# A change to a kernel

A Trainium2 kernel in raw Bass. Each change is traced through the code before it is run; then its result is given, and at the end why.

## The inputs

From the reference program:

~~~python
D_MODEL = 1024
BATCH = 1
SEQ = 256
DEPTH = 2
PLE_DIM = 256
D_FF = 2752
M_HEADS = 4
M_HEAD_DIM = 256
M_WIDTH = M_HEADS * M_HEAD_DIM
M_CHUNK = 64
CONV_K = 4
A_Q_HEADS = 16
A_KV_HEADS = 4
A_HEAD_DIM = 64
A_GROUP = A_Q_HEADS // A_KV_HEADS
A_WIDTH = A_Q_HEADS * A_HEAD_DIM
A_KV_WIDTH = A_KV_HEADS * A_HEAD_DIM
WINDOW = 128
A_BLOCK = 128
EPS = 1e-6
N_IN = 4 * M_WIDTH + 2 * M_HEADS + A_WIDTH + 2 * A_KV_WIDTH + 2 * D_MODEL
D_MIX = D_MODEL
A_DIM = D_MIX // 4
A_GROUPS = 4
A_CHUNK = 128
B_HEAD_DIM = 128
B_DIM = D_MIX // 2
B_HEADS = B_DIM // B_HEAD_DIM
B_CONV = 4
B_CHUNK = 64
C_HEAD_DIM = 64
C_DIM = D_MIX - A_DIM - B_DIM
C_HEADS = C_DIM // C_HEAD_DIM
C_CONFIGS = ((128, 1), (512, 4), (2048, 16))
C_QBLOCK = 128
ROPE_THETA = 10000.0
IN_SIZES = (A_DIM, A_DIM, 3 * B_DIM, B_DIM, B_HEADS, B_HEADS, C_DIM, C_DIM, C_DIM)
D_IN = sum(IN_SIZES)
D_FF_2 = ((8 * D_MODEL // 3 + 127) // 128) * 128
N_EXPERTS = 8
TOP_K = 2
N_DENSE = (DEPTH + 1) // 2
def setup_inputs(seed=0):
    out = dict(first_inputs(seed))
    for name, value in second_inputs(seed + 1).items():
        if name != "x":
            out[name + "_2"] = value
    return out
def setup_inputs(seed=0):
    import zlib
    import numpy as np
    out = dict(_drawn_inputs(seed))
    spreads = {}
    factors = {'ffn1_norm': 2.697,
     'm_conv_b': 8.0,
     'm_igate_b': 46.714,
     'm_out_norm': 3.387,
     'a_q_norm': 8.0,
     'a_k_norm': 6.312,
     'a_sinks': 31.293,
     'ple_norm': 4.234,
     'a_ln_g_2': 26.464,
     'a_ln_b_2': 25.271,
     'a_bs_2': 22.019,
     'b_norm_g_2': 7.558}
    for name, (base, spread) in spreads.items():
        noise = np.random.default_rng([zlib.crc32(name.encode()), seed]).standard_normal(out[name].shape)
        drawn = base * np.exp(spread * noise) if base else spread * noise
        out[name] = __import__('jax').numpy.asarray(drawn.astype(out[name].dtype))
    for name, factor in factors.items():
        out[name] = (out[name] * factor).astype(out[name].dtype)
    return out
~~~

## The kernel

This version passes the check below. Parts that the changes do not touch are left out, as marked.

~~~python
from contextlib import ExitStack, contextmanager
import numpy as np
import concourse.bass as bass
from concourse import mybir
F32 = mybir.dt.float32
F32R = mybir.dt.float32r
U32 = mybir.dt.uint32
ALU = mybir.AluOpType
ACT = mybir.ActivationFunctionType
AX = mybir.AxisListType
P = 128
T = 256
D = 1024
KT = D // P
LAYERS = 2
# ... lines 16 to 18 left out
ALPHA = float((2.0 * LAYERS) ** 0.25)
SLAB = 2048
RAW = 3
SPLIT = 3
WIDE = 256
CHUNKS = 11
# ... lines 25 to 29 left out
EXPERTS = 8
def ffn_stream(parts):
    chunks = [(g, u, d, at, c) for g, u, d, at in parts for c in range(CHUNKS)]
    out = []
    for i, (g, u, d, at, c) in enumerate(chunks):
        out += [((g, u), at, "gu", (c, 0)), ((g, u), at, "gu", (c, 1))]
        if i:
            _, _, d0, at0, c0 = chunks[i - 1]
            out.append((d0, at0, "rows", 2 * P * c0))
    _, _, d0, at0, c0 = chunks[-1]
    return out + [(d0, at0, "rows", 2 * P * c0)]
# ... lines 41 to 58 left out
def layer2_stream(l):
    s = cols("w_in_2", (l,), QKV1, 6)
    for first in (AV1, AU1, CQ1, CK1, CV1, Z1, Z1 + WIDE):
        s += cols("w_in_2", (l,), first, 1)
# ... lines 63 to 71 stand in the diff
        for name, w in (("m_conv_w", 64), ("m_conv_b", 16), ("m_out_norm", 8), ("a_q_norm", 1),
                        ("a_k_norm", 1), ("a_sinks", 16), ("m_igate_b", 1), ("m_fgate_b", 1),
# ... lines 74 to 97 left out
    one = np.zeros((P, N_CONST), np.float32)
# ... lines 99 to 134 left out
class Count:
    def __init__(self, eng, slabs):
        self.eng, self.slabs = eng, slabs
        self.n = {}
        self.block = 0
    def get(self, key):
        return self.n.get(key, 0)
    def add(self, key, k=1):
        self.n[key] = self.get(key) + k
        return self.n[key]
    def at(self, name, value):
        assert value > 0, name
        return value
    def next(self, name, k=1):
        return self.at(name, self.add(("seen", name), k))
    def one(self, name):
        self.add(("made", name))
        return 1
    def own(self, name):
        return self.at(name, self.get(("made", name)))
    def slab(self):
        return self.add("slab") - 1
    def due(self, m):
        out = []
        while self.get("conv") <= min(m, self.slabs - 1):
            out.append(self.add("conv") - 1)
        return out
    def align(self):
        for who in ("act_unit", "dve_unit"):
            if self.get(who) % 2:
                self.add(who)
SEMS = """slab_in0 slab_in1 slab_in2 hi_done lo_done slab_used setup_in setup_done p_in
row_in0 row_in1 var_ready dev_ready sw_in sw_hi sw_ready acc_full g_full t_full u_ready x_hi h_hi ss_ready rinv_ready pr_ready sp_ready ple_mul
act_step dve_step act_full dve_full act_free dve_free
sq_ready std_ready std_taken x2_ready resid sil_ready h_mul h_ready
gate_abs gate_ln rows_ready conv_done qk_ready sqa_ready an_ready
# ... lines 171 to 180 stand in the diff
        def sb(name, width, dt=F32):
            return ctx.enter_context(nc.sbuf_tensor(name, [P, width], dt))
        def ps(name, banks):
            return ctx.enter_context(nc.psum_tensor(name, [P, banks, 512], F32))
        S = {name: ctx.enter_context(nc.semaphore(name)) for name in SEMS}
# ... lines 186 to 189 left out
        U = sb("U", 2 * D)
        x2 = sb("x2", 2 * KT * T, F32R)
        x2m = sb("x2m", 2 * KT * T, F32R)
# ... lines 193 to 198 left out
        ones = sb("ones", T)
# ... lines 200 to 203 left out
        acc = ps("acc", 4)
        actb = ps("actb", 2)
        dveb = ps("dveb", 2)
# ... lines 207 to 209 left out
        ht3 = ht[:, :].rearrange("p (b d) -> p b d", b=2)
        u3 = U[:, :].rearrange("p (b d) -> p b d", b=2)
        gain3 = gain[:, :].rearrange("p (s d) -> p s d", s=2)
        x2v = x2[:, :].rearrange("p (s k t) -> p s k t", s=2, k=KT)
        x2mv = x2m[:, :].rearrange("p (s k t) -> p s k t", s=2, k=KT)
        h2v = x2m[:, 0:2048].rearrange("p (b s k t) -> p b s k t", b=2, s=2, k=2)
        psv = x2m[:, 2048:3072].rearrange("p (s k t) -> p s k t", s=2, k=2)
        ss, rinv_t, mv_t, st_t, dev = nrm[:, 0:2], nrm[:, 2:4], nrm[:, 4:8], nrm[:, 8:32], nrm[:, 32:34]
        def piece(t3, b, dh):
            return t3[:, b, dh * 512:(dh + 1) * 512]
        def asf(ap):
            return ap.bitcast(F32)
        def c1(name, rows=P, first=0, width=None):
            o, w = CONST[name]
            return con[0:rows, o + first:o + first + (width or w)]
# ... lines 225 to 228 left out
        def cut(width, at=None):
            o = off[0] if at is None else at
            if at is None:
                off[0] += width
            assert o + width <= MIXW, (o, width)
            return mix[:, o:o + width]
# ... lines 235 to 272 left out
        X = cut(8 * P, at=12672)
# ... lines 274 to 281 left out
        comb = cut(96, at=17840)
# ... lines 283 to 289 left out
        OT, silz = U[:, 0:1024], U[:, 1024:2048]
        sqo = MT
# ... lines 292 to 297 stand in the diff
        def t2(name, first=0, width=None):
            o, w = CONST2[name]
            return tab[:, o + first:o + first + (width or w)]
# ... lines 301 to 303 left out
        block = ctx.enter_context(nc.Block())
        @block.sync
        def _(sp):
            sp.dma_start(ht3, x_t).then_inc(S["setup_in"], 16)
            sp.dma_start(par[:, :], params).then_inc(S["setup_in"], 16)
            sp.dma_start(con[:, :], const).then_inc(S["setup_in"], 16)
            raw3 = raw[:, :].rearrange("p (r f) -> p r f", r=RAW)
            for r in range(RAW):
                sp.dma_start(raw3[:, r, :], stream[r]).then_inc(S[f"slab_in{r}"], 16)
# ... lines 313 to 324 stand in the diff
        @block.gpsimd
        def _(pool):
            nc.gpsimd.memset(ones[:, :], 1.0)
            nc.gpsimd.memset(eps[:, 0:1], EPS)
            nc.gpsimd.memset(eps[:, 1:2], EPS_LN).then_inc(S["setup_done"], 1)
        @block.tensor
        def _(pe):
            c = Count(pe, n_slabs)
            owner = {}
            def mm(out, lhs, rhs, start, stop):
                return pe.matmul(out, lhs, rhs, start=start, stop=stop, skip_group_check=True)
            def mm3(out, lh, ll, rh, rl, start, stop):
                mm(out, lh, rh, start, False)
                mm(out, lh, rl, False, False)
                return mm(out, ll, rh, False, stop)
            def unit(who, freed_by):
                k = c.get(who + "_unit")
                c.add(who + "_unit")
                if (who, k % 2) in owner:
                    name, v = owner[who, k % 2]
                    pe.wait_ge(S[name], c.at(name, v))
                owner[who, k % 2] = (freed_by, c.add(("frees", freed_by)))
                return bank_of[who][:, k % 2, :]
            def slab():
                n = c.slab()
                pe.wait_ge(S["lo_done"], c.at("lo_done", n + 1))
                s = n % SPLIT
                return wh[:, s * SLAB:(s + 1) * SLAB], wl[:, s * SLAB:(s + 1) * SLAB]
# ... lines 353 to 375 left out
            def by_tokens(bank, x, k, b, w, first, width, start, stop):
                h, l = w
                xh, xl = x[:, 0, k, b * P:(b + 1) * P], x[:, 1, k, b * P:(b + 1) * P]
                mm(bank, xh, h[:, first:first + width], start, False)
                mm(bank, xh, l[:, first:first + width], False, False)
                return mm(bank, xl, h[:, first:first + width], False, stop)
# ... lines 382 to 403 left out
            def ffn(chunks):
                c.align()
                def gate_up(k):
                    w = [slab(), None]
                    for b in range(2):
                        bank = unit("act", "h_mul")
                        for i in range(KT):
                            if k == 0 and i % 4 == 0:
                                pe.wait_ge(S["x2_ready"], c.next("x2_ready"))
                            if b == 0 and i == 4:
                                w[1] = slab()
                            m = by_tokens(bank, x2v, i, b, w[i // 4], i % 4 * 512, 512, i == 0, i == KT - 1)
                            if b == 1 and i == 3:
                                m.then_inc(S["slab_used"], 1)
                        m.then_inc(S["slab_used" if b else "g_full"], 1)
                def turn(k):
                    bank = unit("dve", "h_ready")
                    for b in range(2):
                        pe.wait_ge(S["h_mul"], c.next("h_mul"))
                        o = (k % 2) * 512 + b * T
                        for f in range(2):
                            m = pe.transpose(bank[:, f * T + b * P:f * T + (b + 1) * P],
                                             HF[c.block][:, o + f * P:o + (f + 1) * P], c1("ident"))
                    m.then_inc(S["t_full"], 1)
                def down(k):
                    pe.wait_ge(S["h_ready"], c.next("h_ready"))
                    row_tiles(h2v[:, k % 2], 0, k == 0, k == chunks - 1)
                for k in range(chunks):
                    gate_up(k)
                    if k:
# ... lines 434 to 439 stand in the diff
                for k in range(KT):
                    o = k * GATES
                    m = mm3(bank[0:GATES, 0:T], swh[:, o:o + GATES], swl[:, o:o + GATES], x2v[:, 0, k, :], x2v[:, 1, k, :],
                            k == 0, k == KT - 1)
                m.then_inc(S["dve_full"], 1)
# ... lines 445 to 587 left out
            def layer2(l):
# ... lines 589 to 705 left out
                pe.wait_ge(S["yp_ready"], c.next("yp_ready", 3))
                c.add(("frees", "yp_ready"), 2)
                pe.wait_ge(S["ha_ready"], c.at("ha_ready", 8 * layers1 + 2 * (l + 1)))
                for j in range(4):
                    row_tiles(x2mv, 2 * j, j == 0, j == 3)
# ... lines 711 to 717 stand in the diff
            def route():
                pe.wait_ge(S["sw_ready"], c.next("sw_ready"))
                pe.wait_ge(S["x2_ready"], c.at("x2_ready", c.get(("seen", "x2_ready")) + 4))
                bank = unit("dve", "top_logits")
                for b in range(2):
# ... lines 723 to 728 stand in the diff
                layer1(l)
            turn_tokens(ht3)
            if layers2:
                pe.wait_ge(S["tab_in"], 16)
            for l in range(layers2):
                c.block = 1
                layer2(l)
        @block.scalar
        def _(act):
            c = Count(act, n_slabs)
            go = nc.scalar.activation
            def ahead(to):
                for m in c.due(to):
                    r, d = m % RAW, m % SPLIT
                    act.wait_ge(S[f"slab_in{r}"], c.at(f"slab_in{r}", 16 * (m // RAW + 1)))
                    if m >= SPLIT:
                        act.wait_ge(S["slab_used"], c.at("slab_used", m - SPLIT + 1))
                    go(wh[:, d * SLAB:(d + 1) * SLAB], raw[:, r * SLAB:(r + 1) * SLAB],
                       ACT.Copy).then_inc(S["hi_done"], c.one("hi_done"))
            def slab():
                n = c.slab()
                ahead(n + 2)
                return n
# ... lines 752 to 760 left out
            def x_hi(b):
# ... lines 762 to 771 left out
                   accum_out=ss[:, b:b + 1]).then_inc(S["ss_ready"], c.one("ss_ready"))
            def roots(b, n):
                act.wait_ge(S["ss_ready"], c.own("ss_ready"))
                go(dev[:, b:b + n], ss[:, b:b + n], ACT.Sqrt, bias=eps[:, 0:1]).then_inc(S["dev_ready"], c.one("dev_ready"))
            def deviations():
                for b in range(2):
                    act.wait_ge(S["var_ready"], c.next("var_ready"))
                    go(dev[:, b:b + 1], mv_t[:, 2 * b + 1:2 * b + 2], ACT.Sqrt,
                       bias=eps[:, 1:2]).then_inc(S["dev_ready"], c.one("dev_ready"))
            def bank_in(full=None):
                k = c.get("act_unit")
                c.add("act_unit")
                if full is None:
                    act.wait_ge(S["act_full"], c.next("act_full"))
                else:
                    act.wait_ge(S["slab_used"], c.at("slab_used", full + 1))
                return actb[:, k % 2, :]
# ... lines 789 to 796 left out
            def ffn(chunks, scaled, beside=None):
# ... lines 798 to 800 left out
                made = c.get(("seen", "h_mul"))
                for k in range(chunks):
# ... lines 803 to 817 left out
                    act.wait_ge(S["t_full"], c.next("t_full"))
                    go(h2v[:, k % 2, 0], dveb[:, k % 2, :].rearrange("p (f t) -> p f t", f=2),
                       ACT.Copy).then_inc(S["h_hi"], c.one("h_hi"))
                    if k:
                        ahead(n + 5)
                    if beside is not None:
# ... lines 824 to 829 stand in the diff
            def heads_in(dst, tokens=False):
                n = slab()
# ... lines 832 to 958 left out
            def layer2(l):
# ... lines 960 to 1018 left out
                for i in range(2 + 2):
                    if i < 2:
                        nk = i + 1
                        sc = scb2[:, i * 1024:i * 1024 + 4 * nk * P].rearrange("p (h k) -> p h k", h=4)
                        st = small2[:, (i % 2) * 32:(i % 2 + 1) * 32]
# ... lines 1024 to 1035 left out
                load_gain()
                load_gain()
# ... lines 1038 to 1044 stand in the diff
                    c.align()
                    deviations()
# ... lines 1047 to 1050 left out
            def conv_out(j):
                go(QKC[c.block][:, j * 512:(j + 1) * 512], CACC[c.block][:, (j % 2) * 512:(j % 2 + 1) * 512], ACT.Silu).then_inc(S["qk_ready"], c.one("qk_ready"))
# ... lines 1053 to 1061 left out
            if layers2:
                act.dma_start(tab, const2).then_inc(S["tab_in"], 16)
                act.dma_start(gmw, gmlp_w[0]).then_inc(S["gmlp_in"], 16)
                act.wait_ge(S["tab_in"], 16)
                act.wait_ge(S["gmlp_in"], 16)
            for l in range(layers2):
                c.block = 1
                layer2(l)
        @block.vector
        def _(dve):
            c = Count(dve, n_slabs)
            V = nc.vector
            TT, STT, TS = V.tensor_tensor, V.scalar_tensor_tensor, V.tensor_scalar
            def ahead(to):
                for m in c.due(to):
                    r, d = m % RAW * SLAB, m % SPLIT * SLAB
                    dve.wait_ge(S["hi_done"], c.at("hi_done", m + 1))
                    TT(wl[:, d:d + SLAB], raw[:, r:r + SLAB], asf(wh[:, d:d + SLAB]),
                       ALU.subtract).then_inc(S["lo_done"], c.one("lo_done"))
            def slab():
                n = c.slab()
                ahead(n + 2)
                return n
            def bank_in(full=None):
                k = c.get("dve_unit")
                c.add("dve_unit")
                if full is None:
                    dve.wait_ge(S["dve_full"], c.next("dve_full"))
                else:
                    dve.wait_ge(S["slab_used"], c.at("slab_used", full + 1))
                return dveb[:, k % 2, :]
# ... lines 1093 to 1097 left out
                V.tensor_copy(hi, src).then_inc(S["dve_step"], c.one("dve_step"))
# ... lines 1099 to 1104 left out
            def gain_row():
                row = c.add("row") - 1
                dve.wait_ge(S[f"row_in{row % 2}"], 16 * (row // 2 + 1))
                return gain3[:, row % 2, :]
# ... lines 1109 to 1155 left out
            def layer_norm(turned=True):
# ... lines 1157 to 1159 left out
                for b in range(2):
# ... lines 1161 to 1163 left out
                    st, mv = st_t[:, 12 * b:12 * b + 12], mv_t[:, 2 * b:2 * b + 2]
# ... lines 1165 to 1185 left out
            def ffn(chunks, up_scale, beside=None):
                c.align()
                ahead(c.get("slab") + 2)
                for k in range(chunks):
                    n = c.get("slab")
                    for b in range(2):
                        dve.wait_ge(S["sil_ready"], c.next("sil_ready"))
                        o = (k % 2) * 512 + b * T
                        STT(HF[c.block][:, o:o + T], actb[:, b, T:2 * T], up_scale(k, b), SIL[c.block][:, o:o + T],
                            ALU.mult, ALU.mult).then_inc(S["h_mul"], c.one("h_mul"))
                        ahead(n + 3 + b)
                    c.add("slab", 3 if k else 2)
                    dve.wait_ge(S["h_hi"], c.next("h_hi"))
                    TT(h2v[:, k % 2, 1], dveb[:, k % 2, :].rearrange("p (f t) -> p f t", f=2),
                       asf(h2v[:, k % 2, 0]), ALU.subtract).then_inc(S["h_ready"], c.one("h_ready"))
                    if k:
                        ahead(n + 5)
# ... lines 1203 to 1208 stand in the diff
                n = slab()
                b = bank_in(n)
                if c.get("convs") >= 2:
                    dve.wait_ge(S["qk_ready"], c.at("qk_ready", c.get("convs") - 1))
# ... lines 1213 to 1255 left out
                V.tensor_tensor_scan(F, ones[0:4, :], lf, 0.0, ALU.mult, ALU.add).then_inc(S["dve_step"], c.one("dve_step"))
# ... lines 1257 to 1260 left out
                V.tensor_tensor_scan(M, g, g, 0.0, ALU.max, ALU.max).then_inc(S["dve_step"], c.one("dve_step"))
# ... lines 1262 to 1275 left out
                V.tensor_copy(aks, bank_in()).then_inc(S["dve_free"], c.one("dve_free"))
# ... lines 1277 to 1388 left out
                V.tensor_reduce(st[:, 0:4], sc, AX.X, ALU.max).then_inc(S["dve_step"], c.one("dve_step"))
# ... lines 1390 to 1408 left out
                    V.tensor_reduce(st[:, 12:16], sc, AX.X, ALU.add).then_inc(S["dve_step"], c.one("dve_step"))
# ... lines 1410 to 1421 left out
            def layer2(l):
# ... lines 1423 to 1530 left out
                V.tensor_copy(g4(QD), BC4[:, :, 1, P:T]).then_inc(S["qd_arg"], c.one("qd_arg"))
# ... lines 1532 to 1539 left out
                    V.tensor_copy(c8(Uc, ch), bank_in()).then_inc(S["u_got"], c.one("u_got"))
# ... lines 1541 to 1566 left out
                for j in range(4):
                    slab()
# ... lines 1569 to 1576 stand in the diff
            def norm_gmlp(l):
                g2 = gtok.rearrange("p (s f) -> p s f", s=2)
                st = sm2[:, 20:32]
# ... lines 1580 to 1583 left out
                mv = small2[:, 0:4]
# ... lines 1585 to 1603 left out
            def route():
                b = bank_in()
                lg = comb[:, 0:16]
# ... lines 1607 to 1617 left out
                V.tensor_copy(comb[:, 48:64], ixb[:, :]).then_inc(S["dve_step"], c.one("dve_step"))
# ... lines 1619 to 1624 left out
                TT(comb[:, 40:42], comb[:, 32:34], comb[:, 38:40], ALU.mult).then_inc(S["dve_step"], c.one("dve_step"))
                dve.wait_ge(S["dve_step"], c.own("dve_step"))
                for tt in range(2):
                    TS(comb[:, 64 + 8 * tt:72 + 8 * tt], c1("iota"), comb[:, 48 + 8 * tt:49 + 8 * tt],
                       comb[:, 38 + tt:39 + tt], ALU.is_equal, ALU.mult)
                    last = TS(comb[:, 80 + 8 * tt:88 + 8 * tt], c1("iota"), comb[:, 49 + 8 * tt:50 + 8 * tt],
                              comb[:, 40 + tt:41 + tt], ALU.is_equal, ALU.mult)
                last.then_inc(S["dve_step"], c.one("dve_step"))
# ... lines 1633 to 1638 stand in the diff
                c.align()
                for b in range(2):
                    for dh in range(2):
# ... lines 1642 to 1644 left out
                        TT(s, s, piece(prp.rearrange("p (b d) -> p b d", b=2), b, dh), ALU.mult).then_inc(S["ple_mul"], c.one("ple_mul"))
# ... lines 1646 to 1658 left out
def _launch(inputs, layers1, layers2, bacc, run):
    plan = [x for l in range(layers1) for x in layer1_stream(l)] + \
           [x for l in range(layers2) for x in layer2_stream(l)]
    stream = np.zeros((len(plan), P, SLAB), np.float32)
    for n, (name, at, kind, first) in enumerate(plan):
        w = None if kind == "gu" else inputs[name][at]
        if kind == "cols":
            piece = w[:, first:first + WIDE]
            stream[n].reshape(P, KT, WIDE)[:, :, :piece.shape[1]] = piece.reshape(KT, P, -1).transpose(1, 0, 2)
        elif kind == "gu":
            c, s = first
            for j in range(2):
                piece = inputs[name[j]][at][4 * s * P:4 * (s + 1) * P, WIDE * c:WIDE * (c + 1)]
                stream[n].reshape(P, 4, 2, WIDE)[:, :, j, :piece.shape[1]] = piece.reshape(4, P, -1).transpose(1, 0, 2)
        else:
            piece = w[first:first + 2 * P]
# ... lines 1675 to 1680 stand in the diff
        params[:v.shape[0], PAR[name, l]:PAR[name, l] + v.shape[1]] = v
    def feat(v):
# ... lines 1683 to 1703 left out
    rows_w = np.ascontiguousarray(np.broadcast_to(np.stack(lines)[:, None, :], (len(lines), P, D)))
    const, const2 = constants()
    gm = np.zeros((LAYERS, P, 512 + 512), np.float32)
    for l in range(LAYERS):
        gm[l, :, 0:512] = inputs["a_ws_2"][l].transpose(2, 0, 1).reshape(P, 512)
# ... lines 1709 to 1715 stand in the diff
    }
    nc = bacc.Bacc("TRN2", target_bir_lowering=False, num_devices=1)
# ... lines 1718 to 1722 left out
~~~

## The check

Each version is built for the chip and then run in the instruction-level simulator with its race detector on. The run must end, and the outputs must be finite and agree with the reference within bounds. A version can fail by a data race, a semaphore race, a deadlock, NaN or inf, wrong values, a read of memory that it has not written, or a refusal by the build. The simulator fills memory that was never written with NaN and refuses most reads of bytes that still belong to an earlier tile.

## Change 1, to the kernel above

~~~diff
--- before.py
+++ after.py
@@ -63,9 +63,18 @@
     s += rows("w_out_2", (l,), 4)
     if l == 0:
         s += ffn_stream([("ffn_w_gate_2", "ffn_w_up_2", "ffn_w_down_2", (0,))])
-    else:
-        s += ffn_stream([("moe_w_gate_2", "moe_w_up_2", "moe_w_down_2", (0, e)) for e in range(EXPERTS)])
     return s
+ORDER = (0, 3, 1, 4, 2, 5, 6, 7)
+BLOCKS = tuple(2 if 2 * T // (r + 1) > P else 1 for r in ORDER)
+STEPS = EXPERTS * CHUNKS
+def expert_slabs():
+    out = []
+    for k in range(STEPS + 2):
+        if k < STEPS:
+            out += [(k // CHUNKS, 3 * (k % CHUNKS)), (k // CHUNKS, 3 * (k % CHUNKS) + 1)]
+        if k >= 2:
+            out.append(((k - 2) // CHUNKS, 3 * ((k - 2) % CHUNKS) + 2))
+    return out
 def param_columns():
     at, n = {}, 0
     for l in range(LAYERS):
@@ -171,10 +180,12 @@
 arg_ready w_ready s_ready den_ready hm_ready sqm_ready sigo_ready hm_split sg_ready gated x2m_ready
 sc_masked nmx_ready exp_ready p_ready pt_ready ha_ready psplit_ready out_done
 tab_in gmlp_in gv_arg gv_std top_logits col_ready bc_ready dt_arg dt_ready ec_arg ec_ready g_ready xt_ready x_new ml_ready y_ready
-gelu_ready gv_ready ya_ready yp_ready cqk_ready rope_ready silz_ready qd_arg qd_exp qd_ready rv_ready u_got wt_ready
+eid_ready sel_ready oh_ready oht_ready y_out sc_full sc_done gelu_ready gv_ready ya_ready yp_ready cqk_ready rope_ready silz_ready qd_arg qd_exp qd_ready rv_ready u_got wt_ready
 st_ready o_ready vn_ready top_arg top_exp comb_ready""".split()
-def build(nc, stream, x_t, p_t, params, rows_w, small_w, const, const2, gmlp_w, out, layers1=LAYERS, layers2=LAYERS):
-    n_slabs = stream.shape[0]
+def build(nc, stream, experts, x_t, p_t, params, rows_w, small_w, const, const2, gmlp_w, out, layers1=LAYERS, layers2=LAYERS):
+    n_dense = stream.shape[0]
+    order = expert_slabs() if layers2 == LAYERS else []
+    n_slabs = n_dense + len(order)
     PAR, n_par = param_columns()
     ctx = ExitStack()
     with ctx:
@@ -292,6 +303,14 @@
         scb2 = BC
         ptb2 = qkvc[:, 0:2048]
         sil2, hf2 = DT, AT
+        mx3 = x2m[:, 2048:4096].rearrange("p (s k t) -> p s k t", s=2, k=KT)
+        slots = cut(T, at=2432)
+        rt = cut(1024, at=14720)
+        oh = cut(512, at=10624)
+        oht = cut(1024, at=11648)
+        yb = cut(2 * D, at=12672)
+        perm = cut(32, at=11136)
+        ids = ctx.enter_context(nc.sbuf_tensor("ids", [P, EXPERTS], U32))
         ixb = ctx.enter_context(nc.sbuf_tensor("ixb", [P, 16], U32))
         SCB, PTB, SMALL, SIL, HF, CACC, QKC = ([a, b] for a, b in (
             (scb, scb2), (ptb, ptb2), (small, small2), (sil, sil2), (hf, hf2), (cacc, cacc2), (qkc, qkvc)))
@@ -313,12 +332,19 @@
             def load(n, r):
                 sp.wait_ge(S["lo_done"], n - RAW + 1)
                 sp.dma_start(raw3[:, r, :], stream[n]).then_inc(S[f"slab_in{r}"], 16)
-            turns = n_slabs // RAW
+            turns = n_dense // RAW
             with sp.Fori(1, turns) as i:
                 for r in range(RAW):
                     load(i * RAW + r, r)
-            for n in range(turns * RAW, n_slabs):
+            for n in range(turns * RAW, n_dense):
                 load(n, n % RAW)
+            if order:
+                sp.wait_ge(S["eid_ready"], 1)
+                eid = [sp.value_load(ids[0:1, r:r + 1], min_val=0, max_val=EXPERTS - 1) for r in ORDER]
+                for j, (i, w) in enumerate(order):
+                    n = n_dense + j
+                    sp.wait_ge(S["lo_done"], n - RAW + 1)
+                    sp.dma_start(raw3[:, n % RAW, :], experts[eid[i], w]).then_inc(S[f"slab_in{n % RAW}"], 16)
             sp.wait_ge(S["u_ready"], 4 * (4 * layers1 + 2 * layers2 + (1 if layers1 else 0)))
             sp.dma_start(out, ht3).then_inc(S["out_done"], 16)
             sp.wait_ge(S["out_done"], 16)
@@ -434,6 +460,95 @@
                         down(k - 1)
                     turn(k)
                 down(chunks - 1)
+            def moe():
+                def source(i):
+                    return x2v if i % 2 == 0 else mx3
+                def gate_up(k):
+                    i = k // CHUNKS
+                    w = [slab(), None]
+                    for b in range(BLOCKS[i]):
+                        last = b == BLOCKS[i] - 1
+                        bank = unit("act", "h_mul")
+                        if k % CHUNKS == 0 and b == 0:
+                            pe.wait_ge(S["x2_ready"], c.next("x2_ready", 2 * BLOCKS[i]))
+                        for f in range(KT):
+                            if b == 0 and f == 4:
+                                w[1] = slab()
+                            m = by_tokens(bank, source(i), f, b, w[f // 4], f % 4 * 512, 512, f == 0, f == KT - 1)
+                            if last and f == 3:
+                                m.then_inc(S["slab_used"], 1)
+                        m.then_inc(S["slab_used" if last else "g_full"], 1)
+                def turn(k):
+                    nb = BLOCKS[k // CHUNKS]
+                    bank = unit("dve", "h_ready")
+                    for b in range(nb):
+                        pe.wait_ge(S["h_mul"], c.next("h_mul"))
+                        o = (k % 2) * 512 + b * T
+                        for f in range(2):
+                            m = pe.transpose(bank[:, f * T + b * P:f * T + (b + 1) * P],
+                                             HF[c.block][:, o + f * P:o + (f + 1) * P], c1("ident"))
+                    m.then_inc(S["t_full"], 1)
+                def down(k):
+                    i = k // CHUNKS
+                    pe.wait_ge(S["h_ready"], c.next("h_ready"))
+                    w = slab()
+                    for b in range(BLOCKS[i]):
+                        for dh in range(2):
+                            if k % CHUNKS == 0 and i:
+                                pe.wait_ge(S["sc_done"], c.at("sc_done", 4 * (i - 1) + 2 * b + dh + 1))
+                            for f in range(2):
+                                m = by_tokens(acc[:, 2 * b + dh, :], h2v[:, k % 2], f, b, w, f * D + dh * 512, 512,
+                                              k % CHUNKS == 0 and f == 0, k % CHUNKS == CHUNKS - 1 and f == 1)
+                            if k % CHUNKS == CHUNKS - 1 and b * 2 + dh < 2 * BLOCKS[i] - 1:
+                                m.then_inc(S["acc_full"], 1)
+                    m.then_inc(S["slab_used"], 1)
+                def scatter(i):
+                    pe.wait_ge(S["y_out"], c.next("y_out", 2 * BLOCKS[i]))
+                    if i:
+                        pe.wait_ge(S["sc_done"], c.at("sc_done", 4 * i))
+                    for t in range(2):
+                        for dh in range(2):
+                            for b in range(BLOCKS[i]):
+                                o = (i % 2) * 512 + b * T + t * P
+                                m = mm(acc[:, 2 * t + dh, :], oht[:, o:o + P], yb[:, b * D + dh * 512:b * D + (dh + 1) * 512],
+                                       b == 0, b == BLOCKS[i] - 1)
+                            m.then_inc(S["sc_full"], 1)
+                def turn_onehot(i):
+                    pe.wait_ge(S["oh_ready"], c.next("oh_ready"))
+                    bank = unit("dve", "oht_ready")
+                    for b in range(BLOCKS[i]):
+                        for t in range(2):
+                            m = pe.transpose(bank[:, b * T + t * P:b * T + (t + 1) * P],
+                                             oh[:, t * T + b * P:t * T + (b + 1) * P], c1("ident"))
+                    m.then_inc(S["t_full"], 1)
+                def gather(i, first, count):
+                    n = BLOCKS[i] * P
+                    per = 512 // n
+                    for g in range(first, first + count):
+                        bank = unit("dve", "x2_ready")
+                        for j in range(per):
+                            for t in range(2):
+                                m = mm(bank[:, j * n:(j + 1) * n], ht3[:, t, (g * per + j) * P:(g * per + j + 1) * P],
+                                       oh[:, t * T:t * T + n], t == 0, t == 1)
+                        m.then_inc(S["t_full"], 1)
+                turn_onehot(0)
+                gather(0, 0, 2 * BLOCKS[0])
+                for k in range(STEPS + 2):
+                    if k < STEPS:
+                        gate_up(k)
+                    if k > 2 and (k - 2) % CHUNKS == 0:
+                        scatter((k - 2) // CHUNKS - 1)
+                    if 1 <= k <= STEPS:
+                        turn(k - 1)
+                    if k >= 2:
+                        down(k - 2)
+                    i = k // CHUNKS + 1
+                    if i < EXPERTS and k % CHUNKS == 5:
+                        turn_onehot(i)
+                        gather(i, 0, BLOCKS[i])
+                    if i < EXPERTS and k % CHUNKS == 6:
+                        gather(i, BLOCKS[i], BLOCKS[i])
+                scatter(EXPERTS - 1)
             def small_weights(bank):
                 pe.wait_ge(S["sw_ready"], c.next("sw_ready"))
                 pe.wait_ge(S["x2_ready"], c.next("x2_ready", 4))
@@ -711,7 +826,7 @@
                 turn_tokens(ht3)
                 if l == LAYERS - 1:
                     route()
-                    ffn(CHUNKS * EXPERTS)
+                    moe()
                 else:
                     ffn(CHUNKS)
                     turn_tokens(ht3)
@@ -723,6 +838,15 @@
                     for k in range(KT):
                         m = by_tokens(bank[:, b * 8:b * 8 + 8], x2v, k, b, (swh, swl), 8 * k, 8, k == 0, k == KT - 1)
                 m.then_inc(S["dve_full"], 1)
+                c.add(("seen", "x2_ready"), 4)
+                pe.wait_ge(S["sel_ready"], c.next("sel_ready"))
+                bank = unit("dve", "dve_free")
+                sel = comb[:, 16:32]
+                mm(bank[:, 0:8], t2("causal"), sel[:, 0:8], True, True)
+                mm(bank[:, 8:16], ones[:, 0:P], sel[:, 0:8], True, False)
+                mm(bank[:, 8:16], t2("causal"), sel[:, 8:16], False, True)
+                mm(bank[:, 16:24], ones[:, 0:P], sel[:, 0:8], True, False)
+                mm(bank[:, 16:24], ones[:, 0:P], sel[:, 8:16], False, True).then_inc(S["dve_full"], 1)
             pe.wait_ge(S["setup_done"], c.at("setup_done", 1))
             pe.wait_ge(S["setup_in"], 48)
             for l in range(layers1):
@@ -824,6 +948,81 @@
                         beside(k)
                 c.add("slab")
                 c.add(("seen", "h_mul"), 2 * chunks)
+            def moe():
+                def oht_copy(i):
+                    k = c.add("dve_unit") - 1
+                    act.wait_ge(S["t_full"], c.next("t_full"))
+                    n = BLOCKS[i] * T
+                    go(oht[:, (i % 2) * 512:(i % 2) * 512 + n], dveb[:, k % 2, 0:n],
+                       ACT.Copy).then_inc(S["oht_ready"], c.one("oht_ready"))
+                def slots_hi(i, first, count):
+                    n = BLOCKS[i] * P
+                    per = 512 // n
+                    x = x2v if i % 2 == 0 else mx3
+                    for g in range(first, first + count):
+                        k = c.add("dve_unit") - 1
+                        act.wait_ge(S["t_full"], c.next("t_full"))
+                        go(x[:, 0, g * per:(g + 1) * per, 0:n], dveb[:, k % 2, :].rearrange("p (k t) -> p k t", k=per),
+                           ACT.Copy).then_inc(S["x_hi"], c.one("x_hi"))
+                def silu(k, b, full):
+                    u = c.add("act_unit") - 1
+                    if full is None:
+                        act.wait_ge(S["g_full"], c.next("g_full"))
+                    else:
+                        act.wait_ge(S["slab_used"], c.at("slab_used", full))
+                    if k >= 2:
+                        act.wait_ge(S["h_mul"], c.at("h_mul", made[0] + muls(k - 2) + min(b, BLOCKS[(k - 2) // CHUNKS] - 1) + 1))
+                    o = (k % 2) * 512 + b * T
+                    go(SIL[c.block][:, o:o + T], actb[:, u % 2, 0:T],
+                       ACT.Silu).then_inc(S["sil_ready"], c.one("sil_ready"))
+                def muls(k):
+                    return sum(BLOCKS[j // CHUNKS] for j in range(k))
+                c.align()
+                made = [c.get(("seen", "h_mul"))]
+                first = c.get("slab")
+                oht_copy(0)
+                slots_hi(0, 0, 2 * BLOCKS[0])
+                ahead(first + 2)
+                n = first
+                for k in range(STEPS + 2):
+                    i = k // CHUNKS
+                    if k < STEPS and BLOCKS[i] == 2:
+                        silu(k, 0, None)
+                        ahead(n + 3)
+                        silu(k, 1, n + 2)
+                        ahead(n + 4)
+                    elif k < STEPS:
+                        ahead(n + 3)
+                        silu(k, 0, n + 2)
+                        ahead(n + 4)
+                    if k < STEPS:
+                        n += 2
+                    if 1 <= k <= STEPS:
+                        u = c.add("dve_unit") - 1
+                        w = BLOCKS[(k - 1) // CHUNKS] * P
+                        act.wait_ge(S["t_full"], c.next("t_full"))
+                        go(h2v[:, (k - 1) % 2, 0, :, 0:w], dveb[:, u % 2, :].rearrange("p (f t) -> p f t", f=2)[:, :, 0:w],
+                           ACT.Copy).then_inc(S["h_hi"], c.one("h_hi"))
+                    if k >= 2:
+                        n += 1
+                        ahead(n + 2)
+                    if k >= 2 and (k - 2) % CHUNKS == CHUNKS - 1:
+                        j = (k - 2) // CHUNKS
+                        if j:
+                            act.wait_ge(S["sc_full"], c.at("sc_full", 4 * j))
+                        for b in range(BLOCKS[j]):
+                            for dh in range(2):
+                                if 2 * b + dh < 2 * BLOCKS[j] - 1:
+                                    act.wait_ge(S["acc_full"], c.next("acc_full"))
+                                else:
+                                    act.wait_ge(S["slab_used"], c.at("slab_used", n))
+                                go(yb[:, b * D + dh * 512:b * D + (dh + 1) * 512], acc[:, 2 * b + dh, :],
+                                   ACT.Copy).then_inc(S["y_out"], c.one("y_out"))
+                    if i + 1 < EXPERTS and k % CHUNKS == 5:
+                        oht_copy(i + 1)
+                        slots_hi(i + 1, 0, BLOCKS[i + 1])
+                    if i + 1 < EXPERTS and k % CHUNKS == 6:
+                        slots_hi(i + 1, BLOCKS[i + 1], BLOCKS[i + 1])
             def std512(scale):
                 s = stdbuf()
                 go(s, bank_in(), ACT.Sqrt, bias=eps[:, 0:1], scale=scale).then_inc(S["std_ready"], c.one("std_ready"))
@@ -1038,7 +1237,7 @@
                 if l == LAYERS - 1:
                     act.wait_ge(S["top_arg"], c.next("top_arg"))
                     go(comb[:, 32:34], comb[:, 34:36], ACT.Exp).then_inc(S["top_exp"], c.one("top_exp"))
-                    ffn(CHUNKS * EXPERTS, False)
+                    moe()
                     deviations()
                 else:
                     ffn(CHUNKS, False, lambda k: split_small() if k == 5 else None)
@@ -1203,6 +1402,103 @@
                     if beside is not None:
                         beside(k)
                 c.add("slab")
+            def moe():
+                def onehot(i):
+                    n = BLOCKS[i] * P
+                    r = ORDER[i]
+                    for t in range(2):
+                        last = TS(oh[:, t * T:t * T + n], slots[:, 0:n], perm[:, 16 + 8 * t + r:17 + 8 * t + r], None,
+                                  ALU.is_equal)
+                    last.then_inc(S["oh_ready"], c.one("oh_ready"))
+                def slots_lo(i, first, count):
+                    n = BLOCKS[i] * P
+                    per = 512 // n
+                    x = x2v if i % 2 == 0 else mx3
+                    for g in range(first, first + count):
+                        k = c.add("dve_unit") - 1
+                        dve.wait_ge(S["x_hi"], c.next("x_hi"))
+                        TT(x[:, 1, g * per:(g + 1) * per, 0:n], dveb[:, k % 2, :].rearrange("p (k t) -> p k t", k=per),
+                           asf(x[:, 0, g * per:(g + 1) * per, 0:n]), ALU.subtract).then_inc(S["x2_ready"], c.one("x2_ready"))
+                def mul(k, b):
+                    u = c.add("act_unit") - 1
+                    dve.wait_ge(S["sil_ready"], c.next("sil_ready"))
+                    o = (k % 2) * 512 + b * T
+                    TT(HF[c.block][:, o:o + T], actb[:, u % 2, T:2 * T], SIL[c.block][:, o:o + T],
+                       ALU.mult).then_inc(S["h_mul"], c.one("h_mul"))
+                def add_up(i):
+                    r = ORDER[i]
+                    for t in range(2):
+                        if i:
+                            dve.wait_ge(S["sc_done"], c.own("sc_done"))
+                        for dh in range(2):
+                            dve.wait_ge(S["sc_full"], c.next("sc_full"))
+                            STT(piece(u3, t, dh), acc[:, 2 * t + dh, :], perm[:, 8 * t + r:8 * t + r + 1], piece(u3, t, dh),
+                                ALU.mult, ALU.add).then_inc(S["sc_done"], c.one("sc_done"))
+                first = c.get("slab")
+                onehot(0)
+                c.add("dve_unit")
+                slots_lo(0, 0, 2 * BLOCKS[0])
+                for t in range(2):
+                    last = TS(u3[:, t, :], ht3[:, t, :], ALPHA, None, ALU.mult)
+                last.then_inc(S["dve_step"], c.one("dve_step"))
+                dve.wait_ge(S["dve_step"], c.own("dve_step"))
+                ahead(first + 2)
+                n = first
+                for k in range(STEPS + 2):
+                    i = k // CHUNKS
+                    if k < STEPS and BLOCKS[i] == 2:
+                        mul(k, 0)
+                        ahead(n + 3)
+                        mul(k, 1)
+                    elif k < STEPS:
+                        ahead(n + 3)
+                        mul(k, 0)
+                    if k > 2 and (k - 2) % CHUNKS == 0:
+                        add_up((k - 2) // CHUNKS - 1)
+                    if k < STEPS:
+                        ahead(n + 4)
+                        n += 2
+                    if 1 <= k <= STEPS:
+                        u = c.add("dve_unit") - 1
+                        w = BLOCKS[(k - 1) // CHUNKS] * P
+                        dve.wait_ge(S["h_hi"], c.next("h_hi"))
+                        TT(h2v[:, (k - 1) % 2, 1, :, 0:w], dveb[:, u % 2, :].rearrange("p (f t) -> p f t", f=2)[:, :, 0:w],
+                           asf(h2v[:, (k - 1) % 2, 0, :, 0:w]), ALU.subtract).then_inc(S["h_ready"], c.one("h_ready"))
+                    if k >= 2:
+                        n += 1
+                        ahead(n + 2)
+                    if i + 1 < EXPERTS and k % CHUNKS == 3:
+                        onehot(i + 1)
+                    if i + 1 < EXPERTS and k % CHUNKS == 5:
+                        c.add("dve_unit")
+                        slots_lo(i + 1, 0, BLOCKS[i + 1])
+                    if i + 1 < EXPERTS and k % CHUNKS == 6:
+                        slots_lo(i + 1, BLOCKS[i + 1], BLOCKS[i + 1])
+                add_up(EXPERTS - 1)
+            def last_norm():
+                g = gain_row()
+                gb = gain_row()
+                dve.wait_ge(S["sc_done"], c.own("sc_done"))
+                for b in range(2):
+                    st, mv = st_t[:, 12 * b:12 * b + 12], mv_t[:, 2 * b:2 * b + 2]
+                    for dh in range(2):
+                        m = V.bn_stats(st[:, 6 * dh:6 * dh + 6], piece(u3, b, dh))
+                    m.then_inc(S["dve_step"], c.one("dve_step"))
+                    dve.wait_ge(S["dve_step"], c.own("dve_step"))
+                    V.bn_aggr(mv, st).then_inc(S["var_ready"], c.one("var_ready"))
+                    dve.wait_ge(S["var_ready"], c.own("var_ready"))
+                    for dh in range(2):
+                        m = STT(piece(ht3, b, dh), piece(u3, b, dh), mv[:, 0:1], g[:, dh * 512:(dh + 1) * 512],
+                                ALU.subtract, ALU.mult)
+                    m.then_inc(S["dve_step"], c.one("dve_step"))
+                    dve.wait_ge(S["dve_step"], c.own("dve_step"))
+                    dve.wait_ge(S["dev_ready"], c.next("dev_ready"))
+                    V.reciprocal(rinv_t[:, b:b + 1], dev[:, b:b + 1]).then_inc(S["dve_step"], c.one("dve_step"))
+                    dve.wait_ge(S["dve_step"], c.own("dve_step"))
+                    for dh in range(2):
+                        h = piece(ht3, b, dh)
+                        STT(h, h, rinv_t[:, b:b + 1], gb[:, dh * 512:(dh + 1) * 512],
+                            ALU.mult, ALU.add).then_inc(S["u_ready"], c.one("u_ready"))
             def of_token(k, b):
                 return rinv_t[:, b:b + 1]
             def conv(j, name, l, tile_count, bias=None):
@@ -1569,8 +1865,8 @@
                 layer_norm()
                 if l == LAYERS - 1:
                     route()
-                    ffn(CHUNKS * EXPERTS, lambda k, b: comb[:, 8 * b + k // CHUNKS:8 * b + k // CHUNKS + 1])
-                    layer_norm(False)
+                    moe()
+                    last_norm()
                 else:
                     ffn(CHUNKS, lambda k, b: 1.0, lambda k: split_small() if k == 5 else None)
                     layer_norm()
@@ -1633,6 +1929,37 @@
                 dve.wait_ge(S["dve_step"], c.own("dve_step"))
                 TT(lg, comb[:, 64:80], comb[:, 80:96], ALU.add).then_inc(S["comb_ready"], c.one("comb_ready"))
                 dve.wait_ge(S["comb_ready"], c.own("comb_ready"))
+                sel = comb[:, 16:32]
+                TS(sel, lg, 0.0, None, ALU.is_gt).then_inc(S["sel_ready"], c.one("sel_ready"))
+                V.tensor_tensor_scan(slots, ones[:, :], ones[:, :], 0.0, ALU.mult, ALU.add)
+                dve.wait_ge(S["sel_ready"], c.own("sel_ready"))
+                b = bank_in()
+                key, rank, among, wh_is, idf = rt[:, 0:8], rt[:, 8:16], rt[:, 64:128], rt[:, 128:192], rt[:, 16:24]
+                of8 = lambda t: t.rearrange("p (a b) -> p a b", a=8)
+                inner = lambda t: t.unsqueeze(1).to_broadcast([P, 8, 8])
+                outer = lambda t: t.unsqueeze(2).to_broadcast([P, 8, 8])
+                STT(key, b[:, 16:24], 8.0, c1("iota"), ALU.mult, ALU.subtract).then_inc(S["dve_step"], c.one("dve_step"))
+                TT(sel, b[:, 0:16], sel, ALU.mult).then_inc(S["dve_free"], c.one("dve_free"))
+                dve.wait_ge(S["dve_step"], c.own("dve_step"))
+                TT(of8(among), inner(key), outer(key), ALU.is_gt).then_inc(S["dve_step"], c.one("dve_step"))
+                dve.wait_ge(S["dve_step"], c.own("dve_step"))
+                V.tensor_reduce(rank, of8(among), AX.X, ALU.add).then_inc(S["dve_step"], c.one("dve_step"))
+                dve.wait_ge(S["dve_step"], c.own("dve_step"))
+                TT(of8(wh_is), inner(rank), outer(c1("iota")), ALU.is_equal).then_inc(S["dve_step"], c.one("dve_step"))
+                dve.wait_ge(S["dve_step"], c.own("dve_step"))
+                TT(of8(among), of8(wh_is), inner(c1("iota")), ALU.mult).then_inc(S["dve_step"], c.one("dve_step"))
+                dve.wait_ge(S["dve_step"], c.own("dve_step"))
+                V.tensor_reduce(idf, of8(among), AX.X, ALU.add).then_inc(S["dve_step"], c.one("dve_step"))
+                dve.wait_ge(S["dve_step"], c.own("dve_step"))
+                V.tensor_copy(ids[:, :], idf).then_inc(S["eid_ready"], c.one("eid_ready"))
+                dve.wait_ge(S["dve_free"], c.own("dve_free"))
+                spread = rt[:, 256:512].rearrange("p (s a b) -> p s a b", s=4, a=8)
+                for q in range(4):
+                    last = TT(spread[:, q], inner(comb[:, 8 * q:8 * q + 8]), of8(wh_is), ALU.mult)
+                last.then_inc(S["dve_step"], c.one("dve_step"))
+                dve.wait_ge(S["dve_step"], c.own("dve_step"))
+                V.tensor_reduce(perm.rearrange("p (s a) -> p s a", s=4), spread, AX.X, ALU.add).then_inc(S["dve_step"], c.one("dve_step"))
+                dve.wait_ge(S["dve_step"], c.own("dve_step"))
             for l in range(layers1):
                 layer1(l)
             if layers1:
@@ -1675,6 +2002,16 @@
             for f in range(2):
                 part = piece[f * P:(f + 1) * P]
                 stream[n, :part.shape[0], f * D:(f + 1) * D] = part
+    slabs = np.zeros((EXPERTS, 3 * CHUNKS, P, SLAB), np.float32)
+    for e in range(EXPERTS):
+        gate, up, down = (inputs[name][0, e] for name in ("moe_w_gate_2", "moe_w_up_2", "moe_w_down_2"))
+        for c in range(CHUNKS):
+            for k in range(2):
+                for j, w in ((0, gate), (1, up)):
+                    piece = w[4 * k * P:4 * (k + 1) * P, WIDE * c:WIDE * (c + 1)]
+                    slabs[e, 3 * c + k].reshape(P, 4, 2, WIDE)[:, :, j] = piece.reshape(4, P, WIDE).transpose(1, 0, 2)
+            piece = down[2 * P * c:2 * P * (c + 1)]
+            slabs[e, 3 * c + 2] = piece.reshape(2, P, D).transpose(1, 0, 2).reshape(P, SLAB)
     PAR, n_par = param_columns()
     params = np.zeros((P, n_par), np.float32)
     def put(name, l, v):
@@ -1709,7 +2046,7 @@
         gm[l, :, 512:768] = inputs["a_ln_g_2"][l][None]
         gm[l, :, 768:1024] = inputs["a_ln_b_2"][l][None]
     arrays = {
-        "stream": stream,
+        "stream": stream, "experts": slabs,
         "x_t": np.ascontiguousarray(inputs["x"][0].reshape(2, P, D).transpose(1, 0, 2)),
         "p_t": np.ascontiguousarray(inputs["p"][:, 0].transpose(0, 2, 1).reshape(LAYERS, 2, P, T).transpose(0, 2, 1, 3)),
         "params": params, "rows_w": rows_w, "small_w": small, "const": const, "const2": const2, "gmlp_w": gm,
~~~

### Trace

1. The diff, in order.
- `layer2_stream`: the expert slabs leave the dense stream. New `ORDER`, `BLOCKS`, `STEPS` and `expert_slabs`.
- SEMS: seven new names. `build` gains `experts`, `n_dense` and `order`, and `n_slabs` is now `n_dense + len(order)`.
- Buffers: `mx3` in x2m; `slots`, `rt`, `oh`, `oht`, `yb` and `perm` in mix; `ids` in SBUF.
- SP: dense loads stop at `n_dense`, then a wait on `eid_ready`, eight `value_load`s, and the expert DMAs into `raw3`.
- PE: `moe` (gather, gate/up, turn, down, scatter); `route` gains counting matmuls.
- ACT: `moe` replaces the expert `ffn`.
- DVE: `moe` and `last_norm`; `route` gains ranking and writes `ids` and `perm`.
- Host: array `experts`.

2. Block sizes. `2 * T // (r + 1) > P` gives 512, 256, 170, 128 for r = 0..3, so r = 0, 1, 2 have two blocks and the rest one. With ORDER this is BLOCKS = (2,1,2,1,2,1,1,1). There are 512 assignments in all, so the expert of rank r holds at most 512/(r+1) tokens: rank 3 at most 128, and ranks 0 to 2 at most 256, since each token picks an expert once. Capacity is sufficient.

3. Slab order. k=0 and k=1 give slabs 0,1 and 3,4; k=2 gives 6,7 and then slab 2 of step 0. The last two trips give only down slabs. The total is 3*88 = 264. PE calls `gate_up(k)`, then `down(k-2)`: two slabs, then one. This agrees with the list.

4. Ranking. `key = 8*count - iota` has no ties. `among[a,b] = key[b] > key[a]`, and its sum over b is the rank of a. `wh_is[a,b] = rank[b] == a`; multiplied by iota and summed, it gives the expert at rank a. `perm` holds two weight groups at 0:16 and two position groups at 16:32, which `perm[:, 16 + 8 * t + r]` matches. Unselected tokens have position 0, while `slots` is a scan of ones starting at 1. The contents of `causal` are in left-out lines.

5. Counting matmuls. The groups in one bank are opened one after the other. By the Trainium skill's PSUM page, a `start` clears bits and not data, so columns 0:8 survive the start at 8:16, and each two-matmul group finishes before the next start. `dve_full` is posted by the last one, and TensorE matmuls complete in program order. This closes.

6. SP. Is `ids` written before it is read? `V.tensor_copy(ids[:, :], idf)` increments `eid_ready`, and SP waits for 1. All partitions get the value because the total was formed with `ones`. The slab numbering `n = n_dense + j` continues `n % RAW`, so the `slab_in` counts continue as `16 * (m // RAW + 1)`. The data path is sound, but no expert slab is loaded before DVE has run `route`.

7. Does any engine demand an expert slab before `route` finishes? The Count class is unchanged: `while self.get("conv") <= min(m, self.slabs - 1)`. All Counts are built with `n_slabs`, now `n_dense + 264`. In the old kernel the slabs past w_out came from the static stream, which needed no result of routing.

For l = 1, `layer2_stream` now ends with `s += rows("w_out_2", (l,), 4)`, so the last four dense slabs are n_dense-4 .. n_dense-1. DVE in `layer2` runs:
`for j in range(4): slab()`
and then `layer_norm()`, `route()`, `moe()`. `slab()` is `n = c.slab(); ahead(n + 2)`. By hand:
- j=0: n = n_dense-4, ahead(n_dense-2): dense only.
- j=1: n = n_dense-3, ahead(n_dense-1): dense only.
- j=2: n = n_dense-2, ahead(n_dense): m = n_dense, the first expert slab.
- j=3: n = n_dense-1, ahead(n_dense+1).

At j=2 the limit `min(n_dense, n_slabs - 1)` is n_dense, so m = n_dense is due. DVE issues `dve.wait_ge(S["hi_done"], n_dense + 1)`.

8. Who posts that `hi_done`? Only ACT's `ahead`, for m = n_dense, after `act.wait_ge(S[f"slab_in{r}"], 16 * (n_dense // RAW + 1))`. The final 16 of that count comes from the expert DMA with j = 0. SP issues it after `sp.wait_ge(S["eid_ready"], 1)`. `eid_ready` is posted in DVE's `route()`, later on the same DVE stream than the blocked wait. The cycle is DVE, ACT, SP, DVE.

9. Could the slab count be lower on DVE at this point, so that j=3 does not reach n_dense? `moe` takes `first = c.get("slab")` and `ahead(first + 2)`, and PE waits for `lo_done` n+1 with its own n. These agree with the stream only if four w_out slabs end at n_dense. The old `ffn` began with `ahead(c.get("slab") + 2)` under the same convention. The four `slab()` calls match the four tiles PE consumes with `row_tiles(x2mv, 2 * j, ...)`. A DVE count behind the stream would have left earlier slabs unconverted in the passing version. The question stays open only in the direction of failure.

10. Could SP have loaded expert slabs earlier, in the first RAW loads? Those are `stream[r]` for r = 0..2, all dense. The Fori and its tail stop at `n_dense`. No other DMA writes `raw`. ACT is also caught: its own `slab()` has the same `ahead(n + 2)`. The cycle holds whether or not ACT reaches it first, since DVE's wait needs the missing slab in either case.

11. Remaining places. `yb` 12672..14720 abuts `rt` at 14720..15744; `oh` ends at 11136 where `perm` starts; `oht` 11648..12672 ends where `yb` starts. The placement of DT and AT is left out. In `scatter`, acc is rewritten after `y_out`, and the next `down` waits for `sc_done` per bank. `mx3` takes x2m 2048:4096, beyond `h2v` at 0:2048. The first gather overwrites x2 after `route`'s matmuls, which `dve_full` and `sel_ready` order.

12. Weighing. The arithmetic of routing and the bank handshakes close as far as printed. The lookahead of two slabs, harmless while the stream was static, now crosses into slabs whose addresses depend on `route`. DVE is expected to halt at the third w_out slab of layer 1, on every schedule and every input, before any of the new expert code runs. A hang is forecast.

Verdict before the run: it deadlocks (chance of passing: 4 in 100).

### Result

The version deadlocked.

~~~text
DeadlockException: Deadlock detected!
simulate(): machine quiescent with 7 timeline(s) still parked — deadlock:
  Core 0: SP waits for DVE, DVE waits for ACT, ACT waits for SP.
  The program has branches, so an instruction said to be still to come may never run.
  Core 0: SP is stuck at I-99 (TensorLoad, kernel.py:343): eid_ready (Sem183) is 0 and must be >= 1. DVE I-26272 (TensorCopy, kernel.py:1954) would add 1, but comes 55 instructions after I-26178, where DVE is stuck.
  Core 0: DVE is stuck at I-26178 (TensorTensor, kernel.py:1278): hi_done (Sem103) is 293 and must be >= 294. ACT I-21775 (Activation, kernel.py:870) would add 1, but comes 1 instruction after I-21774, where ACT is stuck; 263 more instructions would add to it.
  Core 0: ACT is stuck at I-21774 (EventSemaphore, just before kernel.py:870): slab_in2 (Sem102) is 1552 and must be >= 1568. SP I-175 (DMACopy, kernel.py:347) would add 16, but comes 25 instructions after I-99, where SP is stuck; 87 more instructions would add to it.
  Core 0: PL is stuck at I-27407 (EventSemaphore, just after kernel.py:355): barrier_Pool_Activation_PE_DVE_SP_gather (Sem96) is 0 and must be >= 4. SP I-27404 (Drain, just after kernel.py:349) would add 1, but comes 554 instructions after I-99, where SP is stuck; 3 more instructions would add to it.
  Core 0: PE is stuck at I-13969 (EventSemaphore, just before kernel.py:423): u_ready (Sem119) is 44 and must be >= 45. DVE I-26200 (TensorScalarPtr, kernel.py:1380) would add 1, but comes 12 instructions after I-26178, where DVE is stuck; 7 more instructions would add to it.
~~~

## Trying a fix

Steps 7, 8 and 10 found this fault: SP lacks `eid_ready`, DVE lacks `hi_done` 294, and ACT lacks `slab_in2` 1568, which is slab 293, the first expert slab. A repair must cap the lookahead of ACT and DVE at `n_dense` until each enters `moe`.

~~~diff
--- before.py
+++ after.py
@@ -860,5 +860,5 @@
         @block.scalar
         def _(act):
-            c = Count(act, n_slabs)
+            c = Count(act, n_dense)
             go = nc.scalar.activation
             def ahead(to):
@@ -981,4 +981,5 @@
                 made = [c.get(("seen", "h_mul"))]
                 first = c.get("slab")
+                c.slabs = n_slabs
                 oht_copy(0)
                 slots_hi(0, 0, 2 * BLOCKS[0])
@@ -1269,5 +1270,5 @@
         @block.vector
         def _(dve):
-            c = Count(dve, n_slabs)
+            c = Count(dve, n_dense)
             V = nc.vector
             TT, STT, TS = V.tensor_tensor, V.scalar_tensor_tensor, V.tensor_scalar
@@ -1436,4 +1437,5 @@
                                 ALU.mult, ALU.add).then_inc(S["sc_done"], c.one("sc_done"))
                 first = c.get("slab")
+                c.slabs = n_slabs
                 onehot(0)
                 c.add("dve_unit")
~~~

Both engines stop converting at slab 292 until `moe`. By then DVE has issued `eid_ready`, so SP can load, and `ahead(first + 2)` converts slabs 293 to 295 in order; slab 295 needs only the dense slabs used. No slab number changes. The risk is the expert code, which now runs for the first time: PE and DVE do not call `c.align()` in `moe` while ACT does, and several placements in mix rest on left-out lines. A pass is more likely than not. Chance of passing: 72 in 100.

The patched version failed with a data race.

~~~text
PsumBankConflict: PSUM bank conflict (core 0): PE WRITE(acc) and the earlier Activation READ(acc) both use PSUM bank 0, partitions 0-31, and nothing orders them: the earlier instruction is Activation instruction #1464 and engine PE is only synchronized with Activation instructions through #1462. Two engines may not access one 2048-byte PSUM bank within the same 32-partition quadrant at the same time, reads included and whether or not their bytes overlap (here partitions 0-127 on Activation and 0-127 on PE): the bank is one single-ported RAM per partition and the hardware does not arbitrate. On trn2 the NEFF runs to completion and NRT reports TRAINIUM_NC_ERROR_TYPE_PSUM_COLLISION (NRT_EXEC_COMPLETED_WITH_ERR, code 1004), a colliding read can return corrupted data and a colliding Activation or DVE write is mostly dropped; measured for every pairing of a PE write, an Activation read or write and a DVE read or write in one block, clean across quadrants and across banks. Order the two with a semaphore wait, or put them on different banks. (neuron-cc's scheduler fences such pairs, in a pas
~~~

### A second try, on top of the first

The deadlock is gone, and another fault that it hid now shows. The message has PE writing `acc` bank 0 after an unordered Activation read; its end is cut. The only printed Activation reads of `acc` are the `yb` copies. They wait for `c.next("acc_full")`, counted from ACT's own `seen`. `acc_full` existed before change 1 and likely counts earlier tiles that DVE took, so the wait is stale. For experts 0 to 6, `ahead(n + 2)` just before still waits for `slab_used` n, the end of `down`. At k = 89 the slabs are exhausted (the last `ahead(n + 4)`, at k = 87, reached slab 263 of 264), so nothing holds the copy behind `down(87)`. Waiting for `slab_used` n before every copy needs no unprinted count. The increments of `acc_full` in `moe` then serve nobody.

~~~diff
--- before.py
+++ after.py
@@ -500,6 +500,4 @@
                                 m = by_tokens(acc[:, 2 * b + dh, :], h2v[:, k % 2], f, b, w, f * D + dh * 512, 512,
                                               k % CHUNKS == 0 and f == 0, k % CHUNKS == CHUNKS - 1 and f == 1)
-                            if k % CHUNKS == CHUNKS - 1 and b * 2 + dh < 2 * BLOCKS[i] - 1:
-                                m.then_inc(S["acc_full"], 1)
                     m.then_inc(S["slab_used"], 1)
                 def scatter(i):
@@ -1014,8 +1012,5 @@
                         for b in range(BLOCKS[j]):
                             for dh in range(2):
-                                if 2 * b + dh < 2 * BLOCKS[j] - 1:
-                                    act.wait_ge(S["acc_full"], c.next("acc_full"))
-                                else:
-                                    act.wait_ge(S["slab_used"], c.at("slab_used", n))
+                                act.wait_ge(S["slab_used"], c.at("slab_used", n))
                                 go(yb[:, b * D + dh * 512:b * D + (dh + 1) * 512], acc[:, 2 * b + dh, :],
                                    ACT.Copy).then_inc(S["y_out"], c.one("y_out"))
~~~

`slab_used` n is posted by the last matmul of `down`, which follows all writes of the expert's banks, and the next write to `acc` is `scatter`, behind `y_out`. Experts 0 to 6 already waited for that count, so no new cycle arises. With no `acc_full` left in `moe`, its earlier count stays whole. What remains open is `last_norm`, the final bounds, and whether the bank read is indeed the last expert's; the numbers in the message fit but do not prove it. Chance of passing: 77 in 100.

The patched version passed the check.

The pass bears out that the `acc_full` wait did not hold the copy. A `yb` copy has to wait for the last matmul into its bank; the end of `down`, for which the patch waits, comes after that. Not every copy had waited for `acc_full`: the last copy of each expert already waited for `slab_used` n. The patched version was not run on a chip. The patch cures the fault and gives up only the last expert's overlap of the bank 0 copy with the bank 1 matmuls. Advancing ACT's count to what had been posted should also serve. That earlier tiles had raised `acc_full` was a guess at left-out lines. No run tested the removal of its increments alone.

## Why change 1 failed

The rule that decides the deadlock is in the code: each queue waits in program order on a semaphore whose increment lies behind the cycle. A chip would hang as well. The passing kernel before the change loaded every slab from `stream`, with no routing result needed, so a lookahead bounded by the whole list was harmless.

The second fault has its own rule. A wait for at least a count is met by any earlier increments of that semaphore, so it orders a read only if the waiter's count starts from what was already posted. `c.next` counts only what its own engine has recorded. Under the Trainium skill's PSUM page, a PE write and an Activation read may not meet in one bank and quadrant. Before the change, no printed ACT line read `acc`. In the new code the conversions ahead of the copies hid the stale count until the slabs ran out.

The trace in hindsight. The forecast of a hang was right. Steps 7 and 8 decided it: the limit in `due` and the cycle DVE, ACT, SP, DVE. The message bears out both, and step 3's 264. Step 9's open doubt about slab counts is settled in the direction it expected.

Step 12's "bank handshakes close as far as printed" was too generous: ACT's `c.next("acc_full")` in `moe` was not examined. The run of the first patch met an unordered read of `acc`, and the patched version, which waits for `slab_used` instead, passed. Steps 4 and 11 rested partly on the left-out `causal` and left-out placements; the patched version passed with them unchanged.

To carry over. When part of a static prefetch stream becomes dependent on a value computed in the kernel, check by number how far every engine's lookahead reaches before that value is posted, and whether its bound still ends at the static part. When an engine starts to wait on a semaphore that others already use, check what its count starts from.
